# Stick-breaking attention: causal mask added on TensorE, stay factors kept in PSUM, running-product tile shared across key chunks

A Trainium2 kernel in Tile, reviewed for correctness before it was run.

## The reference

~~~python
import math
import jax, jax.numpy as jnp
from jax import lax
import numpy as np
D_MODEL = 1024
BATCH = 1
SEQ = 2048
DEPTH = 1
HEAD_DIM = 64
A_GROUPS = 4
A_WIDTH = A_GROUPS * HEAD_DIM
CHUNK = 128
B_HEADS = 6
B_WIDTH = B_HEADS * HEAD_DIM
DIL_PAIRS = ((128, 1), (512, 4), (2048, 16))
C_HEADS_PER_GROUP = 2
C_GROUPS = len(DIL_PAIRS)
C_HEADS = C_GROUPS * C_HEADS_PER_GROUP
C_WIDTH = C_HEADS * HEAD_DIM
C_DILATIONS = tuple(d for (w, d) in DIL_PAIRS for _ in range(C_HEADS_PER_GROUP))
N_OFFSETS = DIL_PAIRS[0][0] // DIL_PAIRS[0][1] + 1
MIX_WIDTH = A_WIDTH + B_WIDTH + C_WIDTH
IN_WIDTH = 2 * A_WIDTH + 3 * B_WIDTH + 3 * C_WIDTH
Q_BLOCK = 128
D_FF = 2816
CONV_WIDTH = 3
ROPE_THETA = 10000.0
EPS = 1e-6
N_MOD = 6
kernel_name = 'hybrid_sgu_stickbreak_dilated_convffn_adaln'
def _rmsnorm(x, g):
    x32 = x.astype(jnp.float32)
    y = x32 * lax.rsqrt(jnp.mean(x32 * x32, axis=-1, keepdims=True) + EPS)
    return (y * g.astype(jnp.float32)).astype(x.dtype)
def _rope_tables(positions):
    inv_freq = ROPE_THETA ** (-jnp.arange(0, HEAD_DIM, 2, dtype=jnp.float32) / HEAD_DIM)
    ang = positions.astype(jnp.float32)[..., None] * inv_freq
    return jnp.cos(ang)[:, :, None, :], jnp.sin(ang)[:, :, None, :]
def _rope(x, cos, sin):
    x32 = x.astype(jnp.float32)
    x1, x2 = jnp.split(x32, 2, axis=-1)
    return jnp.concatenate([x1 * cos - x2 * sin, x2 * cos + x1 * sin], axis=-1).astype(x.dtype)
def _spatial_gating(u, v, g_sgu, w_sp, b_sp):
    bsz, seq, _ = u.shape
    n_chunks = seq // CHUNK
    u = jax.nn.gelu(u)
    v = jax.nn.gelu(v).reshape(bsz, n_chunks, CHUNK, A_GROUPS, HEAD_DIM)
    v = _rmsnorm(v, g_sgu.reshape(A_GROUPS, HEAD_DIM))
    causal = jnp.tril(jnp.ones((CHUNK, CHUNK), dtype=bool))
    w_causal = jnp.where(causal[None], w_sp, 0.0).astype(v.dtype)
    mixed = jnp.einsum('gts,bnsgc->bntgc', w_causal, v) + b_sp.T[:, :, None].astype(v.dtype)
    return u * mixed.reshape(bsz, seq, A_WIDTH)
def _stick_breaking(q, k, v):
    bsz, seq, n_heads, dh = q.shape
    n_blocks = seq // Q_BLOCK
    scale = dh ** -0.5
    k_pos = jnp.arange(seq)
    q_blocks = q.reshape(bsz, n_blocks, Q_BLOCK, n_heads, dh).transpose(1, 0, 2, 3, 4)
    def one_block(args):
        q_blk, blk = args
        q_pos = blk * Q_BLOCK + jnp.arange(Q_BLOCK)
        before = (k_pos[None, :] < q_pos[:, None])[None, None]
        z = jnp.einsum('bqhd,bkhd->bhqk', q_blk, k).astype(jnp.float32) * scale
        log_beta = jax.nn.log_sigmoid(z)
        log_stay = jnp.where(before, jax.nn.log_sigmoid(-z), 0.0)
        tail = lax.cumsum(log_stay, axis=3, reverse=True) - log_stay
        weight = jnp.where(before, jnp.exp(log_beta + tail), 0.0)
        return jnp.einsum('bhqk,bkhd->bqhd', weight.astype(v.dtype), v)
    out = lax.map(one_block, (q_blocks, jnp.arange(n_blocks)))
    return out.transpose(1, 0, 2, 3, 4).reshape(bsz, seq, n_heads * dh)
def _dilated_window(q, k, v):
    bsz, seq, n_heads, dh = q.shape
    n_blocks = seq // Q_BLOCK
    scale = dh ** -0.5
    dil = jnp.array(C_DILATIONS, dtype=jnp.int32)
    offsets = jnp.arange(N_OFFSETS, dtype=jnp.int32)
    head_idx = jnp.arange(n_heads)[None, None, :]
    q_blocks = q.reshape(bsz, n_blocks, Q_BLOCK, n_heads, dh).transpose(1, 0, 2, 3, 4)
    def one_block(args):
        q_blk, blk = args
        q_pos = blk * Q_BLOCK + jnp.arange(Q_BLOCK, dtype=jnp.int32)
        idx = q_pos[:, None, None] - offsets[None, :, None] * dil[None, None, :]
        valid = idx >= 0
        idx = jnp.maximum(idx, 0)
        k_g = k[:, idx, head_idx, :]
        v_g = v[:, idx, head_idx, :]
        z = jnp.einsum('bqhd,bqmhd->bqhm', q_blk, k_g).astype(jnp.float32) * scale
        z = jnp.where(valid.transpose(0, 2, 1)[None], z, -jnp.inf)
        z_max = jnp.max(z, axis=-1, keepdims=True)
        p = jnp.exp(z - z_max)
        denom = jnp.sum(p, axis=-1)
        o = jnp.einsum('bqhm,bqmhd->bqhd', p.astype(v.dtype), v_g) / denom[..., None]
        return o.astype(q.dtype), z_max[..., 0] + jnp.log(denom)
    o, lse = lax.map(one_block, (q_blocks, jnp.arange(n_blocks)))
    o = o.transpose(1, 0, 2, 3, 4).reshape(bsz, seq, C_GROUPS, C_HEADS_PER_GROUP, dh)
    lse = lse.transpose(1, 0, 2, 3).reshape(bsz, seq, C_GROUPS, C_HEADS_PER_GROUP)
    alpha = jax.nn.softmax(lse, axis=2)
    return (o * alpha[..., None].astype(o.dtype)).reshape(bsz, seq, n_heads * dh)
def _causal_dwconv(h, w, b):
    seq = h.shape[1]
    hp = jnp.pad(h, ((0, 0), (CONV_WIDTH - 1, 0), (0, 0)))
    out = b.astype(h.dtype)
    for i in range(CONV_WIDTH):
        out = out + w[i].astype(h.dtype) * hp[:, i:i + seq]
    return out
def setup_inputs(seed: int = 0) -> dict:
    key = jax.random.key(seed)
    ks = jax.random.split(key, 17)
    f32 = jnp.float32
    def nrm(k, shape, s):
        return jax.random.normal(k, shape, f32) * s
    x = nrm(ks[0], (BATCH, SEQ, D_MODEL), 1.0)
    c = nrm(ks[1], (BATCH, D_MODEL), 1.0)
    offset = jax.random.randint(ks[2], (BATCH, 1), 0, 1024, dtype=jnp.int32)
    positions = jnp.arange(SEQ, dtype=jnp.int32)[None, :] + offset
    w_ada = nrm(ks[3], (DEPTH, D_MODEL, N_MOD * D_MODEL), 0.2 * D_MODEL ** -0.5)
    b_ada = nrm(ks[4], (DEPTH, N_MOD * D_MODEL), 0.02)
    g_mix = 1.0 + nrm(ks[5], (DEPTH, D_MODEL), 0.05)
    w_in = nrm(ks[6], (DEPTH, D_MODEL, IN_WIDTH), D_MODEL ** -0.5)
    g_sgu = 1.0 + nrm(ks[7], (DEPTH, A_WIDTH), 0.05)
    w_sp = nrm(ks[8], (DEPTH, A_GROUPS, CHUNK, CHUNK), CHUNK ** -0.5)
    b_sp = 1.0 + nrm(ks[9], (DEPTH, A_GROUPS, CHUNK), 0.1)
    w_out = nrm(ks[10], (DEPTH, MIX_WIDTH, D_MODEL), MIX_WIDTH ** -0.5)
    g_ffn = 1.0 + nrm(ks[11], (DEPTH, D_MODEL), 0.05)
    w_up = nrm(ks[12], (DEPTH, D_MODEL, 2 * D_FF), D_MODEL ** -0.5)
    conv_w = nrm(ks[13], (DEPTH, CONV_WIDTH, 2 * D_FF), CONV_WIDTH ** -0.5)
    conv_b = nrm(ks[14], (DEPTH, 2 * D_FF), 0.02)
    w_down = nrm(ks[15], (DEPTH, D_FF, D_MODEL), D_FF ** -0.5)
    g_final = 1.0 + nrm(ks[16], (D_MODEL,), 0.05)
    return {'x': x, 'c': c, 'positions': positions, 'w_ada': w_ada, 'b_ada': b_ada,
            'g_mix': g_mix, 'w_in': w_in, 'g_sgu': g_sgu, 'w_sp': w_sp, 'b_sp': b_sp,
            'w_out': w_out, 'g_ffn': g_ffn, 'w_up': w_up, 'conv_w': conv_w,
            'conv_b': conv_b, 'w_down': w_down, 'g_final': g_final}
def reference(x, c, positions, w_ada, b_ada, g_mix, w_in, g_sgu, w_sp, b_sp, w_out,
              g_ffn, w_up, conv_w, conv_b, w_down, g_final):
    bsz, seq, _ = x.shape
    cos, sin = _rope_tables(positions)
    splits = np.cumsum([A_WIDTH, A_WIDTH, B_WIDTH, B_WIDTH, B_WIDTH, C_WIDTH, C_WIDTH]).tolist()
    c_act = jax.nn.silu(c)
    for l in range(DEPTH):
        mod = (c_act @ w_ada[l] + b_ada[l])[:, None, :]
        shift1, scale1, gate1, shift2, scale2, gate2 = jnp.split(mod, N_MOD, axis=-1)
        h = _rmsnorm(x, g_mix[l]) * (1.0 + scale1) + shift1
        proj = h @ w_in[l]
        a_u, a_v, b_q, b_k, b_v, c_q, c_k, c_v = jnp.split(proj, splits, axis=-1)
        y_a = _spatial_gating(a_u, a_v, g_sgu[l], w_sp[l], b_sp[l])
        y_b = _stick_breaking(b_q.reshape(bsz, seq, B_HEADS, HEAD_DIM),
                              b_k.reshape(bsz, seq, B_HEADS, HEAD_DIM),
                              b_v.reshape(bsz, seq, B_HEADS, HEAD_DIM))
        y_c = _dilated_window(_rope(c_q.reshape(bsz, seq, C_HEADS, HEAD_DIM), cos, sin),
                              _rope(c_k.reshape(bsz, seq, C_HEADS, HEAD_DIM), cos, sin),
                              c_v.reshape(bsz, seq, C_HEADS, HEAD_DIM))
        y = jnp.concatenate([y_a, y_b, y_c], axis=-1) @ w_out[l]
        x = x + (1.0 + gate1) * y
        h = _rmsnorm(x, g_ffn[l]) * (1.0 + scale2) + shift2
        up = _causal_dwconv(h @ w_up[l], conv_w[l], conv_b[l])
        gate, val = jnp.split(up, 2, axis=-1)
        x = x + (1.0 + gate2) * ((jax.nn.silu(gate) * val) @ w_down[l])
    return _rmsnorm(x, g_final)
_drawn_inputs = setup_inputs
def setup_inputs(seed=0):
    import zlib
    import numpy as np
    out = dict(_drawn_inputs(seed))
    spreads = {}
    factors = {'g_sgu': 4.9, 'conv_b': 4.254}
    for name, (base, spread) in spreads.items():
        noise = np.random.default_rng([zlib.crc32(name.encode()), seed]).standard_normal(out[name].shape)
        drawn = base * np.exp(spread * noise) if base else spread * noise
        out[name] = __import__('jax').numpy.asarray(drawn.astype(out[name].dtype))
    for name, factor in factors.items():
        out[name] = (out[name] * factor).astype(out[name].dtype)
    return out
~~~

## The kernel before

This version passed the check below.

Parts that the change does not touch are left out, as marked.

~~~python
import concourse.bass as bass
import concourse.tile as tile
from concourse import mybir
from concourse.masks import make_identity
F32 = mybir.dt.float32
F32R = mybir.dt.float32r
BF16 = mybir.dt.bfloat16
I32 = mybir.dt.int32
AF = mybir.ActivationFunctionType
ALU = mybir.AluOpType
AX = mybir.AxisListType
PSUM = bass.MemoryType.PSUM
DRAM = bass.MemoryType.DRAM
P = 128
S = 2048
D = 1024
KB = D // P
T = 1024
NC = S // T
TG = 512
DFF = 2816
NF = DFF // P
EPS = 1e-6
DIL = (1, 4, 16)
NEG = -1.0e30
PI = 3.141592653589793
MAGIC = 12582912.0
# ... lines 28 to 37 left out
class Kernel:
# ... lines 39 to 42 left out
    def pool(self, name, side="left", bufs=1, space=None, waits="tile"):
# ... lines 44 to 50 left out
        return self.tc.alloc_tile_pool(**kw)
# ... lines 52 to 55 left out
    def copy(self, site, out, in_):
# ... lines 57 to 61 left out
        else:
            self.nc.gpsimd.tensor_copy(out, in_)
    def tt(self, site, out, a, b, op):
        eng = self.engine(site)
        (self.nc.vector if eng == "v" else self.nc.gpsimd).tensor_tensor(out=out, in0=a, in1=b, op=op)
# ... lines 67 to 86 left out
    def rstd(self, pool, ms, n, width, tag):
        nc = self.nc
        y = pool.tile([P, width], F32, name="rs_y", tag=tag + "y")
        r = pool.tile([P, width], F32, name="rs_r", tag=tag + "r")
# ... lines 91 to 98 left out
    def constants(self):
# ... lines 100 to 102 left out
        self.ident = c.tile([P, P], F32, name="ident")
        make_identity(nc, self.ident)
        self.ones = c.tile([P, P], F32, name="ones")
        nc.gpsimd.memset(self.ones, 1.0)
        self.cact = c.tile([P, KB], F32, name="cact")
# ... lines 108 to 110 left out
        for m, n in (("1", 2), ("2", 4)):
            t = [c.tile([P, 2 * n], F32, name=f"cols{m}{h}") for h in range(KB // n)]
            self.cols["s" + m], self.cols["a" + m] = [x[:, 0:n] for x in t], [x[:, n:2 * n] for x in t]
    def columns(self, name, rows):
        nc = self.nc
        n = sum(r.shape[0] for r in rows) // P
        t = self.p1.tile([n, P], F32, name="rows", tag="tmp2")
# ... lines 118 to 122 left out
        ps = self.ps.tile([P, n], F32, name="rows_ps", tag="av")
        nc.tensor.transpose(ps, t, self.ident[0:n, 0:n])
        c = self.cp.tile([P, n], F32, name=name)
        nc.vector.tensor_copy(c, ps)
        return c
    def band(self):
        nc = self.nc
        self.mask = self.pa.tile([P, 2 * P], F32, name="mask")
# ... lines 131 to 135 left out
    def ada_first(self, q):
        nc, i = self.nc, self.i
        acc = self.pa.tile([P, 512], F32, name="ada_acc", tag="excl")
        for k in range(0, KB, 2):
            pool, tag = ((self.p1, "cs"), (self.pa, "q"))[k // 2 % 2]
            t = pool.tile([P, 2, 2, 256], F32, name="wada", tag=tag)
# ... lines 142 to 147 left out
        ps = self.ps.tile([P, 4], F32, name="ada_ps", tag="tr")
# ... lines 149 to 160 left out
    def ada_rest(self, part):
        nc, i = self.nc, self.i
        acc = self.pa.tile([P, D], F32, name="ada_acc2", tag="khat")
        for k in range(KB):
            t = self.pa.tile([P, D], F32, name="wada2", tag="wh")
            self.load(t, i["w_ada"][0, k * P:(k + 1) * P, part * D:(part + 1) * D])
            self.accumulate(acc, t, k)
        if part in (2, 5):
            d = self.dr.tile([P, D], F32, name=f"gate_acc{part}")
            self.load(d, acc)
            return d
        ps = self.ps.tile([P, KB], F32, name="ada_ps2", tag="av")
# ... lines 173 to 182 left out
    def gate_tile(self, pool, pspool, pstag, part, acc_dram, tmptag, tag=None, tmppool=None):
        nc = self.nc
        g = pool.tile([P, D], F32, name=f"gate{part}", tag=tag or f"gate{part}")
        self.load(g, self.i["b_ada"][0, part * D:(part + 1) * D].partition_broadcast(P))
        acc = (tmppool or pool).tile([P, D], F32, name="gacc", tag=tmptag)
        self.load(acc, acc_dram)
        for nh in range(2):
            sl = slice(nh * 512, (nh + 1) * 512)
            ps = pspool.tile([P, 512], F32, name="gate_ps", tag=pstag)
# ... lines 192 to 194 left out
    def norm_rows(self, pool, rows, tiles, junkpool, junktag, site="lnx"):
        nc = self.nc
        xs = []
        ss = pool.tile([P, 4], F32, name="ln_ss", tag="lns")
        for n, tile_of in tiles:
# ... lines 200 to 202 left out
            for j in range(n):
                junk = junkpool.tile([P, D], BF16, name="ln_junk", tag=junktag)
# ... lines 205 to 213 left out
    def norm_cols(self, pool, pspool, pstag, xs, a, s, hi, lo, ks=range(KB), sites=("lnt", "hlo")):
        nc = self.nc
        n = a[0].shape[1]
        for k in ks:
            ps = pspool.tile([P, TG], F32, name="ln_ps", tag=pstag)
            for j in range(4):
                nc.tensor.transpose(ps[:, j * P:(j + 1) * P], xs[j][:, k * P:(k + 1) * P], self.ident)
            tmp = pool.tile([P, TG], F32, name="ln_tmp", tag="tmp2")
# ... lines 222 to 227 left out
            self.tt(sites[1], lo[k], tmp, hi[k].bitcast(F32), ALU.subtract)
    def norm_group(self, pool, pspool, pstag, src, c, tg, a, s, hT, tiles, between=None, junk=None):
        r0 = c * T + tg * TG
        xs = self.norm_rows(pool, lambda m: src(r0 + m * P), tiles, *(junk or (pool, "tmp2")))
# ... lines 232 to 234 left out
    def act_tiles(self, pool, name, tg):
        return [[pool.tile([P, TG], F32R, name=f"{name}{e}", tag=f"{name}{e}{k}_{tg}") for k in range(KB)] for e in "hl"]
    def in_weights(self, pieces, half, rows=range(2), tiles=None, raws=None, sites=("whi", "wlo")):
        h, l = tiles or [self.p1.tile([P, 4, 256], F32R, name=n, tag=n) for n in ("whi", "wlo")]
        pool, tag = raws or (self.p1, "wraw")
        for r in rows:
            raw = pool.tile([P, 2, 256], F32, name="wraw", tag=tag)
# ... lines 242 to 247 left out
    def unit_t(self, c, hT, pieces, done, halves):
        w = [self.in_weights(pieces, half) for half in range(2)]
        hh, hl = hT
        for fb in range(2):
            st = self.p1.tile([P, 2, T], F32R if halves else F32, name="stage", tag="s8")
            for tg in range(2):
                ps = self.ps.tile([P, TG], F32, name="gm")
# ... lines 255 to 279 left out
    def unit_v(self, c, hT, pieces, done, after={}):
        whl = [self.in_weights(pieces, half) for half in range(2)]
        hh, hl = hT
        for tp in range(4):
            ps = self.ps.tile([P, 2, 256], F32, name="gmv", tag="gm")
# ... lines 285 to 296 left out
    def rope_const(self):
        nc, c = self.nc, self.cp
        row = self.p1.tile([1, P], F32, name="rope_row", tag="rope_row")
        for f in range(32):
            nc.gpsimd.memset(row.rearrange("a (b f) -> a b f", f=32)[:, :, f:f + 1], 10000.0 ** (-2.0 * f / 64.0))
        ps = self.ps.tile([P, 1], F32, name="rope_ps", tag="av")
        nc.tensor.transpose(ps, row, self.ident[0:1, 0:1])
        self.invf = c.tile([P, 1], F32, name="invf")
        nc.vector.tensor_copy(self.invf, ps)
        self.sign = c.tile([P, 1], F32, name="sign")
        for b in range(4):
            nc.gpsimd.memset(self.sign[b * 32:(b + 1) * 32], -1.0 if b % 2 == 0 else 1.0)
        self.halfpi = c.tile([P, 1], F32, name="halfpi")
        nc.gpsimd.memset(self.halfpi, PI / 2.0)
    def rope_tables(self, c):
        nc = self.nc
        tmp = self.p1.tile([P, 2, T], F32, name="pos", tag="s8")
        pi = tmp[:, 0].bitcast(I32)
        self.load(pi, self.i["positions"][0, c * T:(c + 1) * T].partition_broadcast(P))
        sin = self.p1.tile([P, T], F32, name="sin", tag="cs")
        cos = self.p1.tile([P, T], F32, name="cos", tag="cs")
        nc.vector.tensor_copy(sin, pi)
        nc.vector.tensor_scalar(out=sin, in0=sin, scalar1=self.invf, scalar2=None, op0=ALU.mult)
        n = tmp[:, 1]
        nc.vector.tensor_scalar(out=n, in0=sin, scalar1=1.0 / (2.0 * PI), scalar2=MAGIC, op0=ALU.mult, op1=ALU.add)
        nc.vector.tensor_scalar(out=n, in0=n, scalar1=MAGIC, scalar2=None, op0=ALU.subtract)
        for part in _two_pi_parts():
            nc.vector.scalar_tensor_tensor(out=sin, in0=n, scalar=-part, in1=sin, op0=ALU.mult, op1=ALU.add)
        nc.vector.tensor_scalar(out=sin, in0=sin, scalar1=3.1415925, scalar2=-3.1415925, op0=ALU.min, op1=ALU.max)
        nc.vector.scalar_tensor_tensor(out=cos, in0=sin, scalar=-1.0, in1=sin, op0=ALU.mult, op1=ALU.max)
        nc.scalar.activation(cos, cos, AF.Sin, bias=self.halfpi, scale=-1.0)
        nc.scalar.activation(sin, sin, AF.Sin, scale=self.sign)
        return cos, sin
    def rotate(self, c, st, cos, sin, d, dst):
        x, sw = st[:, 0], st[:, 1]
        for b in range(4):
            self.load(sw[b * 32:(b + 1) * 32], x[(b ^ 1) * 32:(b ^ 1) * 32 + 32])
        self.tt("rot1", x, x, cos, ALU.mult)
        self.tt("rot2", sw, sw, sin, ALU.mult)
        o = self.p1.tile([P, 2, T], F32R, name="rot", tag="s8")
        L, y = T // d, o[:, 1].bitcast(F32)
        self.tt("rot3", y.rearrange("p (r i) -> p r i", r=d), x.rearrange("p (i r) -> p r i", r=d),
                sw.rearrange("p (i r) -> p r i", r=d), ALU.add)
        self.split(o[:, 0], o[:, 1], y, "rothi", "rotlo")
# ... lines 341 to 344 left out
    def sgu_const(self):
        nc, i, c = self.nc, self.i, self.p1
        self.wsp_hi = c.tile([P, 4, P], F32R, name="wsp_hi")
        self.wsp_lo = c.tile([P, 4, P], F32R, name="wsp_lo")
        w = self.p1.tile([P, 4, P], F32, name="wsp", tag="tmp2")
        self.load(w, i["w_sp"][0].rearrange("g t s -> t g s"))
        ps = self.ps.tile([P, 4, P], F32, name="wsp_ps", tag="tr")
        for g in range(4):
            nc.tensor.transpose(ps[:, g, :], w[:, g, :], self.ident)
        wt = self.p1.tile([P, 4, P], F32, name="wspt", tag="tmp2")
        nc.vector.tensor_copy(wt, ps)
        nc.gpsimd.affine_select(out=wt, in_=wt, pattern=[[0, 4], [1, P]], compare_op=ALU.is_ge, fill=0.0, base=0,
                                channel_multiplier=-1)
        self.split(self.wsp_hi, self.wsp_lo, wt, "v", "v")
        self.bsp = c.tile([P, 4], F32, name="bsp")
        self.load(self.bsp, i["b_sp"][0].rearrange("g t -> t g"))
        self.gsgu = c.tile([P, 256], F32, name="gsgu")
        self.load(self.gsgu, i["g_sgu"][0].partition_broadcast(P))
    def sgu(self, c, tg, u, v, spare):
# ... lines 364 to 367 left out
        sq = spare.rearrange("p n (g e) -> p (n g) e", e=64)
        self.tt("sgu1", sq, vg, vg, ALU.mult)
        ms = self.p1.tile([P, 16], F32, name="sgu_ms", tag="sgu_ms")
        nc.vector.tensor_reduce(out=ms, in_=sq, axis=AX.X, op=ALU.add)
        r = self.rstd(self.p1, ms, 64, 16, "sgu")
        nc.vector.tensor_tensor(out=vg, in0=vg, in1=r.unsqueeze(2).broadcast_to([P, 16, 64]), op=ALU.mult)
        self.tt("sgu2", v, v, self.gsgu.unsqueeze(1).broadcast_to([P, 4, 256]), ALU.mult)
        vs = self.p1.tile([P, 2, 4, 256], F32R, name="vs", tag="s8")
        vh, vl = vs[:, 0], vs[:, 1]
        self.split(vh, vl, v, "sguhi", "sgulo")
        for g2 in range(2):
            ps = self.ps.tile([P, 2, 4, 64], F32, name="mix_ps", tag="tr")
            for e in range(2):
                g = g2 * 2 + e
                cs = slice(g * 64, (g + 1) * 64)
                nc.tensor.matmul(ps[:, e], self.wsp_hi[:, g, :], vh[:, :, cs], start=True, stop=False)
                nc.tensor.matmul(ps[:, e], self.wsp_hi[:, g, :], vl[:, :, cs], start=False, stop=False)
                nc.tensor.matmul(ps[:, e], self.wsp_lo[:, g, :], vh[:, :, cs], start=False, stop=True)
            for e in range(2):
                g = g2 * 2 + e
                cs = slice(g * 64, (g + 1) * 64)
                nc.vector.scalar_tensor_tensor(out=u[:, :, cs], in0=ps[:, e], scalar=self.bsp[:, g:g + 1],
                                               in1=u[:, :, cs], op0=ALU.add, op1=ALU.mult)
        for fb in range(2):
            ps = self.ps.tile([P, 4, P], F32, name="ya_ps", tag="tr")
            for n in range(4):
                nc.tensor.transpose(ps[:, n, :], u[:, n, fb * P:(fb + 1) * P], self.ident)
            st = self.p1.tile([P, 4, P], F32, name="ya_st", tag="tmp2")
            self.copy("ya", st, ps)
            self.load(self.yT[fb][c][:, tg * TG:(tg + 1) * TG], st.rearrange("p n q -> p (n q)"))
    def head_keys(self, src):
        kk = self.pa.tile([P, T], F32, name="khat")
        if len(src.shape) == 2:
            self.load(kk, src)
        else:
            for e in range(2):
                self.load(kk[64 * e:64 * e + 64], src[e])
        return kk.bitcast(F32R)
    def head_queries(self, src):
        q = self.pa.tile([P, 2, 512], F32, name="q")
# ... lines 408 to 410 left out
    def head_values(self, loads):
        v = self.pa.tile([P, 8, P], F32, name="vhat")
# ... lines 413 to 415 left out
    def fold(self, out, av, n):
        t = self.pa.tile([64, 512], F32, name="fold", tag="fold")
        self.copy("fold", t[:, :n], av[64:128])
        self.nc.vector.tensor_tensor(out=out, in0=av[0:64], in1=t[:, :n], op=ALU.add)
    def stick_const(self):
        self.stay = []
        for k in range(3):
            t = self.pa.tile([P, 513], F32, name=f"stay{k}")
            self.nc.gpsimd.memset(t, 1.0)
            self.stay.append(t)
        self.stay_i = 0
    def stick(self, h, c):
        nc = self.nc
        pair, row = h // 2, (h % 2) * 64
        u, col = h // 4, (h % 4) * P
        khat, vhat = [], []
        for cc in range(c + 1):
            khat.append(self.head_keys(self.bk[pair][cc][h % 2].rearrange("q p t -> (q p) t")))
            vhat.append(self.head_values(lambda v: [(v, self.vd[u][cc][:, col:col + P]
                                                     .rearrange("(b p) f -> p b f", p=P))]))
        for g in range(4 * c, 4 * c + 4):
            go = (g % 4) * 256
            if g % 2 == 0:
                q1, q2 = self.head_queries(self.bq[pair][c][h % 2][:, :, go:go + 512])
                av2 = self.ps.tile([P, 512], F32, name="av", tag="av")
            qo = (g % 2) * 256
            av = av2[:, qo:qo + 256]
            carry = [None, None]
            top = g // 2
            for kc in range(top, -1, -1):
                wh = self.pa.tile([P, 4, 256], F32R, name="wh", tag="wh")
                wl = self.pa.tile([P, 4, 256], F32R, name="wl", tag="wl")
                nbs = []
                for j in range(2):
                    diag = kc == top
                    nb = (2 * g + j) % 4 + 1 if diag else 4
                    nbs.append(nb)
                    n, o = nb * P, 512 - nb * P
                    kk = khat[kc // 2][:, (kc % 2) * 512:]
                    z = self.ps.tile([P, 512], F32, name="z", tag="z")
                    nc.tensor.matmul(z[:, :n], q1[:, qo + j * P:qo + (j + 1) * P], kk[:, :n], start=True, stop=False)
                    nc.tensor.matmul(z[:, :n], q2[:, qo + j * P:qo + (j + 1) * P], kk[:, :n], start=False, stop=True)
                    s = self.stay[self.stay_i]
                    self.stay_i = (self.stay_i + 1) % len(self.stay)
                    b = self.pa.tile([P, 512], F32, name="beta", tag="beta")
                    nc.scalar.activation(s[:, o:512], z[:, :n], AF.Sigmoid, scale=-0.125)
                    nc.scalar.activation(b[:, o:512], z[:, :n], AF.Sigmoid, scale=0.125)
                    if diag:
                        for t, fill in ((s, 1.0), (b, 0.0)):
                            nc.gpsimd.affine_select(out=t[:, 384:512], in_=t[:, 384:512], pattern=[[-1, P]],
                                                    compare_op=ALU.is_gt, fill=fill, base=0, channel_multiplier=1)
                    x = self.pa.tile([P, 513], F32, name="excl", tag="excl")
                    sr = s[:, o:513][:, ::-1]
                    nc.vector.tensor_tensor_scan(x[:, o:513][:, ::-1], sr, sr, 1.0 if diag else carry[j],
                                                 op0=ALU.mult, op1=ALU.bypass)
                    carry[j] = x[:, o:o + 1]
                    self.tt("beta", b[:, o:512], b[:, o:512], x[:, o + 1:513], ALU.mult)
                    tr = self.ps.tile([P, 4, P], F32, name="tr", tag="tr")
                    for e in range(nb):
                        nc.tensor.transpose(tr[:, e, :], b[:, o + e * P:o + (e + 1) * P], self.ident)
                    js = slice(j * P, (j + 1) * P)
                    self.copy("whi_s", wh[:, :nb, js], tr[:, :nb, :])
                    self.tt("v", wl[:, :nb, js], tr[:, :nb, :], wh[:, :nb, js].bitcast(F32), ALU.subtract)
                ops = [(0, 0, wh)]
                if nbs[1] > nbs[0]:
                    ops += [(nbs[0], P, wh), (nbs[0], P, wl)]
                for e in range(1, nbs[0]):
                    ops += [(e, 0, wh), (e, 0, wl)]
                ops.append((0, 0, wl))
                for m, (e, q0, w) in enumerate(ops):
                    last = nc.tensor.matmul(av[:, q0:256], vhat[kc // 2][:, (kc % 2) * 4 + e, :], w[:, e, q0:256],
                                            start=(kc == top and m == 0), stop=(kc == 0 and m == len(ops) - 1))
                yield last.ins, sum(nbs) / 8.0
            if g % 2 == 1:
                ys = self.pa.tile([64, 512], F32, name="ys", tag="ys")
                self.fold(ys, av2, 512)
                self.load(self.yT[2 + pair][c][row:row + 64, go - 256:go + 256], ys)
    def dilated(self, h):
        nc = self.nc
# ... lines 495 to 498 left out
        def vloads(gg):
# ... lines 500 to 509 left out
            return f
        khat, vhat = [], []
        for gg in range(2):
            khat.append(self.head_keys(self.ck[pair][h % 2, :, :, gg * T:(gg + 1) * T]))
            vhat.append(self.head_values(vloads(gg)))
        stat = self.pa.tile([P, 16, 2], F32, name="stat", tag="stat")
        mx = self.pa.tile([P, 16], F32, name="mx", tag="mx")
        per = 16 // d
        for g in range(8):
            if g % 2 == 0:
                q1, q2 = self.head_queries(self.cq[pair][h % 2, :, :, g * 256:g * 256 + 512])
            qo = (g % 2) * 256
            z = self.ps.tile([P, 2, 256], F32, name="zc", tag="z")
            e = self.pa.tile([P, 2, 256], F32, name="ec", tag="beta")
            for j in range(2):
                blk = 2 * g + j
                first = blk % per == 0
                qs = slice(qo + j * P, qo + (j + 1) * P)
                qa, qb = q1[:, qs], q2[:, qs]
                own = khat[blk // 8][:, (blk % 8) * P:(blk % 8 + 1) * P]
                if first:
                    spans = [(slice(P, 2 * P), own)]
                elif blk % 8 == 0:
                    spans = [(slice(0, P), khat[blk // 8 - 1][:, 7 * P:8 * P]), (slice(P, 2 * P), own)]
                else:
                    spans = [(slice(0, 2 * P), khat[blk // 8][:, (blk % 8 - 1) * P:(blk % 8 + 1) * P])]
                for sl, kk in spans:
                    nc.tensor.matmul(z[:, j, sl], qa, kk, start=True, stop=False)
                    nc.tensor.matmul(z[:, j, sl], qb, kk, start=False, stop=True)
                ks = slice(P, 2 * P) if first else slice(0, 2 * P)
                nc.vector.tensor_tensor_reduce(e[:, j, ks], z[:, j, ks], self.mask[:, ks], 0.125, -3.0e38,
                                               ALU.add, ALU.max, stat[:, blk, 0:1])
            nc.vector.tensor_scalar(out=mx[:, 2 * g:2 * g + 2], in0=stat[:, 2 * g:2 * g + 2, 0], scalar1=-1.0,
                                    scalar2=None, op0=ALU.mult)
            tr = self.ps.tile([P, 4, P], F32, name="trc", tag="tr")
            for j in range(2):
                blk = 2 * g + j
                first = blk % per == 0
                ks = slice(P, 2 * P) if first else slice(0, 2 * P)
                nc.scalar.activation(e[:, j, ks], e[:, j, ks], AF.Exp, bias=mx[:, blk:blk + 1],
                                     accum_out=stat[:, blk, 1:2])
                for m in ((1,) if first else (0, 1)):
                    nc.tensor.transpose(tr[:, 2 * j + m, :], e[:, j, m * P:(m + 1) * P], self.ident)
            wh = self.pa.tile([P, 4, P], F32R, name="whc", tag="wh")
            wl = self.pa.tile([P, 4, P], F32R, name="wlc", tag="wl")
            if (2 * g) % per and (2 * g + 1) % per:
                parts = [slice(0, 4)]
            elif (2 * g) % per == 0 and (2 * g + 1) % per == 0:
                parts = [slice(1, 4, 2)]
            else:
                parts = [slice(1, 4)]
            for sl in parts:
                self.copy("whi_d", wh[:, sl, :], tr[:, sl, :])
                self.tt("v", wl[:, sl, :], tr[:, sl, :], wh[:, sl, :].bitcast(F32), ALU.subtract)
            if g % 2 == 0:
                av2 = self.ps.tile([P, 512], F32, name="avc", tag="av")
            av = av2[:, qo:qo + 256]
            kb = 2 * g
            if per == 1:
# ... lines 569 to 571 left out
            for ops in sets:
                for n, (k, j, m, o) in enumerate(ops):
                    for x, w in enumerate((wh, wl)):
                        nc.tensor.matmul(av[:, j * P:(j + m) * P], vhat[k // 8][:, k % 8, :], w[:, o:o + m, :],
                                         start=(n == 0 and x == 0), stop=(n == len(ops) - 1 and x == 1))
            if g % 2 == 1:
                ys = self.pa.tile([64, 512], F32, name="ys", tag="ys")
                self.fold(ys, av2, 512)
                self.load(self.yc[pair][row:row + 64, (g // 2) * 512:(g // 2 + 1) * 512], ys)
        sd = self.statd[h]
        if d == 1:
# ... lines 583 to 588 left out
    def dilated_scales(self):
        nc = self.nc
        t = self.pa.tile([P, 512], F32, name="stats", tag="beta")
# ... lines 592 to 610 left out
    def out_weights(self, acc):
        g1 = self.gate_tile(self.po, self.ps, "gm", 2, acc, "x4", "yraw")
        self.wo_hi, self.wo_lo = [], []
        for k in range(KB):
            raw = self.po.tile([P, D], F32, name="woraw", tag="x4")
            self.load(raw, self.i["w_out"][0, k * P:(k + 1) * P, :])
            self.tt("wom", raw, raw, g1, ALU.mult)
            h = self.po.tile([P, D], F32R, name=f"wo_hi{k}")
            l = self.po.tile([P, D], F32R, name=f"wo_lo{k}")
# ... lines 620 to 623 left out
    def out_proj(self, c, ks=tuple(range(KB)), first=True):
        nc = self.nc
        for tq in range(4):
            o = tq * 256
            t0 = c * T + o
            y = self.po.tile([P, len(ks), 256], F32, name="yraw")
            for m, k in enumerate(ks):
# ... lines 631 to 634 left out
                sc = self.po.tile([P, 256], F32, name="yscale", tag="ysc")
                raw = self.po.tile([P, 256], F32, name="ycraw", tag="ysc")
# ... lines 637 to 642 left out
            for j in range(2):
                row = t0 + j * P
                yh = self.po.tile([P, len(ks), P], F32R, name="yh")
                yl = self.po.tile([P, len(ks), P], F32R, name="yl")
                self.split(yh, yl, y[:, :, j * P:(j + 1) * P], "yhi", "ylo")
                x = self.po.tile([P, D], F32, name="xo")
                x2 = self.x2[row // 256][j * P:(j + 1) * P]
                self.load(x, self.i["x"][0, row:row + P, :] if first else x2)
                for nh in range(2):
                    ns = slice(nh * 512, (nh + 1) * 512)
                    ps = self.ps.tile([P, 512], F32, name="op", tag="gm")
# ... lines 654 to 657 left out
    def ffn_const(self):
# ... lines 659 to 663 left out
        self.halo = self.cp.tile([P, 2 * NF, 2], F32, name="halo")
        nc.gpsimd.memset(self.halo, 0.0)
    def up_weights(self, blk):
        h = self.pw.tile([P, KB, P], F32R, name="wuh")
        l = self.pw.tile([P, KB, P], F32R, name="wul")
        for r in range(2):
            raw = self.pw.tile([P, 4, P], F32, name="wuraw")
# ... lines 671 to 674 left out
    def down_weights(self, f):
        raw = self.pf.tile([P, D], F32, name="wdraw")
        self.load(raw, self.i["w_down"][0, f * P:(f + 1) * P, :])
        self.tt("wdm", raw, raw, self.g2, ALU.mult)
        h = self.pf.tile([P, D], F32R, name="wdh")
        l = self.pf.tile([P, D], F32R, name="wdl")
        self.split(h, l, raw, "wdhi", "wdlo")
        return h, l
    def up_group(self, c, hT, blk, tg, w, last):
        nc = self.nc
        ps = self.fps.tile([P, TG], F32, name="up")
        self.mm3(ps, [(w[0][:, k, :], w[1][:, k, :], hT[0][tg][k], hT[1][tg][k]) for k in range(KB)])
        u = self.pf.tile([P, TG + 2], F32, name="upc")
        nc.gpsimd.tensor_copy(u[:, 0:2], self.halo[:, blk, :] if tg == 0 else last[:, TG:TG + 2])
        self.copy("upc", u[:, 2:], ps)
        t = self.pf.tile([P, TG], F32, name="cv")
# ... lines 691 to 697 left out
    def ffn(self, c, hT, acc, first, hooks, done):
        nc = self.nc
        held = []
        for f in range(NF):
# ... lines 702 to 704 left out
            if hold:
                gx = self.pn.tile([P, 4, TG], F32R, name="gx", tag="fx")
            gs = []
            for tg in range(2):
# ... lines 709 to 714 left out
                else:
                    gh = self.pf.tile([P, TG], F32R, name="gh")
                    gl = self.pf.tile([P, TG], F32R, name="gl")
# ... lines 718 to 726 left out
            for t in range(T // P):
                js = slice((t % 4) * P, (t % 4 + 1) * P)
                for nh in range(2):
                    ns = slice(nh * 512, (nh + 1) * 512)
                    ps = self.fps.tile([P, 512], F32, name="dn")
# ... lines 732 to 755 left out
    def run(self):
# ... lines 757 to 762 left out
        self.bq, self.bk = [[[dr.tile([2, 2, 64, T], F32, name=f"{n}{p}{c}") for c in range(NC)] for p in range(3)]
                            for n in ("bq", "bk")]
        self.cq, self.ck = [[dr.tile([2, 2, 64, S], F32, name=f"{n}{p}") for p in range(3)] for n in ("cq", "ck")]
        self.vd = [[dr.tile([T, 4 * P], F32, name=f"vd{u}{c}") for c in range(NC)] for u in range(3)]
        self.yT = [[dr.tile([P, T], F32, name=f"yT{k}{c}") for c in range(NC)] for k in range(5)]
        self.yc = [dr.tile([P, S], F32, name=f"yc{p}") for p in range(3)]
        self.statd = [dr.tile([S, 2], F32, name=f"stat{h}") for h in range(6)]
        self.scd = [dr.tile([S], F32, name=f"scd{h}") for h in range(6)]
        self.x2 = [dr.tile([256, D], F32, name=f"x2_{t}") for t in range(S // 256)]
# ... lines 772 to 775 left out
        def h_rows(c, tg):
            if c == 0 and tg == 1:
                tiles = [(1, lambda s, d, n, w=w: self.pa.tile(s, d, n, w)) for w in ("wh", "wl", "wh", "q")]
            else:
                tiles = [(1 if w == "cs" else 2, lambda s, d, n, w=w: self.p1.tile(s, d, n, w))
# ... lines 781 to 789 left out
        V_COLS = ([(0, 1280, 256)], [(0, 1536, 128), (128, 2432, 128)], [(0, 2560, 256)])
# ... lines 791 to 799 left out
        banks = [self.ps.tile([P, TG], F32, name="gm", tag=tag) for tag in ("gm", "gm", "gm", "z")]
        vbanks = [self.ps.tile([P, 2, 256], F32, name="gmv", tag=tag) for tag in ("z", "av")]
        for q in range(4):
            self.ada_first(q)
            half = q // 2
            for p in range(3):
                if q % 2 == 0:
                    w[p].append([pool.tile([P, 4, 256], F32R, name=n, tag=t) for n, (pool, t) in
# ... lines 808 to 820 left out
        def v_done(u, c):
            sts = []
            def done(tp, ps):
                if tp % 2 == 0:
                    sts.append(self.p1.tile([P, 4, 4, P], F32R, name="vst", tag="s8"))
# ... lines 826 to 834 left out
        def qk_store(p, fb, tg, ps):
            st = self.p1.tile([P, 2, TG], F32R, name="stage", tag="s8")
# ... lines 837 to 846 left out
        def units(c, hT):
            def b_qk(p):
# ... lines 849 to 852 left out
                return self.unit_t(c, hT, qk_cols(p), done, True)
            def c_qk(p, cs):
                def done(fb, st):
                    self.rotate(c, st, cs[0], cs[1], DIL[p], (self.cq if fb == 0 else self.ck)[p])
                return self.unit_t(c, hT, [(0, 1664 + p * P, P), (P, 2048 + p * P, P)], done, False)
            def v(u, after={}):
                return self.unit_v(c, hT, V_COLS[u], v_done(u, c), after)
            def a():
                uv = {}
                def done_for(name):
                    def done(tp, ps):
                        tg = tp // 2
                        if (name, tg) not in uv:
                            uv[name, tg] = (self.p1.tile([P, 4, 256], F32, name="u", tag="cs") if name == "u" else
                                            self.p1.tile([P, 2, 4, 256], F32, name="v", tag="s8"))
                        t = uv[name, tg] if name == "u" else uv[name, tg][:, 0]
                        self.copy("uc", t[:, (tp % 2) * 2:(tp % 2) * 2 + 2, :], ps)
                        if name == "v" and tp % 2 == 1:
                            self.sgu(c, tg, uv["u", tg], t, uv[name, tg][:, 1])
                    return done
# ... lines 873 to 877 left out
        for tp in range(2, 4):
            ps = self.ps.tile([P, 2, 256], F32, name="gmv", tag="gm")
            self.v_part(ps, w[2], hT[0], tp, range(KB))
            v_store(tp, ps)
        for p in range(2):
            for fb in range(2):
                ps = self.ps.tile([P, TG], F32, name="gm")
# ... lines 885 to 891 left out
        ada = {}
        xs = None
        gT = [[None, None], [None, None]]
        def g_group(c, tg, pspool, pstag):
            gT[0][tg], gT[1][tg] = self.act_tiles(self.pn if tg == 0 else self.pf, "g", tg)
            self.norm_group(self.pn, pspool, pstag, x2_rows, c, tg, self.cols["a2"], self.cols["s2"], gT,
                            [(2, lambda s, d, n: self.pn.tile(s, d, n, "fx"))] * 2)
        aside = []
        def work(units, what, n, c):
# ... lines 901 to 903 left out
            if what == "cqk":
                return c_qk(n, cs)
            if what == "v":
                return v(n)
# ... lines 908 to 913 left out
            return self.out_proj(1, EARLY)
        def finish(names=None):
            while aside and (names is None or any(x[0] in names for x in aside)):
                for _ in aside.pop(0)[1]:
                    pass
        for c, order in enumerate(ORDER):
            u = units(c, hT[c])
            for token in order.split():
# ... lines 922 to 924 left out
                if token != name:
                    aside.append((f"{name}{c}", work(u, what, n, c)))
                elif what in ("st", "sx"):
                    cc = c if what == "st" else 0
                    finish([f"bqk{n // 2}{cc}", f"v{n // 4}{cc}"])
                    credit = 0.0
                    for ins, size in self.stick(n, cc):
                        credit += size * RATE[cc]
                        if aside and credit > 0.0:
                            with tc.issue_after(ins):
                                while aside and credit > 0.0:
                                    cost = next(aside[0][1], None)
                                    if cost is None:
                                        aside.pop(0)
                                    else:
                                        credit -= cost
                elif what in ("bqk", "cqk", "v", "a", "wout", "op", "oa"):
                    for _ in work(u, what, n, c):
                        pass
                    if behind:
                        behind.__exit__(None, None, None)
                        behind = None
                elif what == "vh":
                    finish()
                    if xs is None:
                        xs = h_rows(1, 0)
                    xs2 = []
                    def middle():
                        h_cols(1, 0, xs)
                        xs2.append(h_rows(1, 1))
                    for _ in u[2](n, {1: middle, 3: lambda: h_cols(1, 1, xs2[0])}):
                        pass
                elif what == "hr":
                    xs = h_rows(1, 0)
                elif what == "rope":
                    cs = self.rope_tables(c)
                elif what == "ada":
                    with tc.issue_after(self.stored.ins):
# ... lines 963 to 968 left out
                elif what == "rel":
# ... lines 970 to 972 left out
                    self.ps = _Bufs(self.pool("ps2", space=PSUM), {**BUFS, "gm": 2, "tr": 3})
                    self.po = _Bufs(self.pool("po"), BUFS)
                elif what == "free":
                    finish()
                    self.pa.release()
                    self.pw = _Bufs(self.pool("pw", side="right"), BUFS)
                    self.pn = _Bufs(self.pool("pn", side="right"), BUFS)
        g2acc = ada[5]
        g_group(0, 0, self.ps, "tr")
        for _ in self.out_proj(1, tuple(k for k in range(KB) if k not in EARLY), False):
            pass
        self.po.release()
        self.ps.release()
        self.fps = _Bufs(self.pool("fps", space=PSUM), BUFS)
        self.pf = _Bufs(self.pool("pf"), BUFS)
        g_group(0, 1, self.fps, "dn")
        for c in range(NC):
            acc = [self.pf.tile([P, D], F32, name="acc", tag=f"acc{t}") for t in range(8)]
            gfin = ss = None
            def first():
                if c == 0:
                    self.g2 = self.gate_tile(self.pf, self.fps, "dn", 5, g2acc, "fx", tmppool=self.pn)
                for t in range(8):
                    self.load(acc[t], self.x2[c * 4 + t // 2][(t % 2) * P:(t % 2 + 1) * P])
            def done(t, nh):
                nonlocal gfin, ss
                if t == 0 and nh == 0:
                    gfin = self.pn.tile([P, D], F32, name="gfin", tag="fx")
                    self.load(gfin, i["g_final"].partition_broadcast(P))
                if nh == 0:
                    ss = self.pf.tile([P, 2], F32, name="fs")
                junk = self.pn.tile([P, 512], BF16, name="fjunk", tag="tmp2")
# ... lines 1005 to 1008 left out
            if c + 1 < NC:
                hooks = {tg: (lambda tg=tg: g_group(c + 1, tg, self.fps, "dn")) for tg in range(2)}
            self.ffn(c, gT, acc, first, hooks, done)
        self.pf.release()
# ... lines 1013 to 1017 left out
ENGINES = {"whi0": "a", "wlo0": "pppv", "lnt0": "a", "hlo0": "pppv", "lnt": "va", "lnx00": "avv", "lnx01": "aav", "lnx10": "v", "lnx11": "v", "lnx": "va", "hlo": "pvv", "whi": "v", "wlo": "pvv", "qkhi": "avv", "qklo": "v", "cqk": "a", "rot1": "ppv", "rot2": "pv", "rot3": "v", "rothi": "aav", "rotlo": "pvv", "sgu1": "pv", "sgu2": "p", "sguhi": "ap", "sgulo": "ppv", "ya": "aaav", "fold": "a", "beta": "p", "whi_s": "a", "whi_d": "avv", "wom": "v", "wohi": "aav", "wolo": "pv", "ysc": "pv", "yhi": "av", "ylo": "pv", "wuhi": "v", "wulo": "pvv", "wdm": "p", "wdhi": "av", "wdlo": "ppv", "upc": "av", "gv": "pppv", "ghi": "ap", "glo": "ppv", "vhi": "av", "vlo": "v", "uc": "v"}
BUFS = {"gm": 3, "z": 2, "tr": 2, "av": 1, "wraw": 2, "whi": 3, "wlo": 3, "s8": 3, "cs": 2, "tmp2": 2, "khat": 3, "vhat": 2, "q": 2, "beta": 4, "excl": 4, "wh": 2, "wl": 2, "fold": 1, "ys": 1, "x4": 2, "yraw": 2, "ysc": 4, "yh": 2, "yl": 2, "xo": 3, "wuraw": 4, "wul": 3, "wuh": 3, "wdraw": 2, "fx": 2, "up": 3, "dn": 5, "wdh": 2, "wdl": 2, "upc": 3, "cv": 3, "gh": 4, "gl": 4, "fs": 4, "fry": 2, "frr": 2}
WOUT = 6
EARLY = (0, 1, 5, 6, 7)
RATE = (0.354, 3.21)
ORDER = ("st1 rope st3 st0 ada5 st2 cqk1 cqk2 ada3 cqk0 a ada4 v2 ~bqk2 hr0 vh1 st4",
         "ada2 v1 rope cqk0 dil0 cqk1 v2 sx5 cqk2 dil3 dil5 bqk0 dil2 ~v0 dil1 dil4 bqk2 ~a ~bqk1 scales rel wout ~op0 st1 st5 st4 st0 st3 ~oa st2 free")
class _Bufs:
    def __init__(self, pool, bufs):
        self.p, self.b = pool, bufs
    def tile(self, shape, dtype, name, tag=None):
        tag = tag or name
        return self.p.tile(shape, dtype, name=name, tag=tag, bufs=self.b.get(tag, 1))
    def release(self):
        self.p.release()
_INS = ["x", "c", "positions", "w_ada", "b_ada", "g_mix", "w_in", "g_sgu", "w_sp", "b_sp", "w_out", "g_ffn", "w_up",
        "conv_w", "conv_b", "w_down", "g_final"]
def kernel(**inputs):
    import numpy as np
    import concourse.bacc as bacc
    from concourse.bass_utils import run_bass_kernel_spmd
    nc = bacc.Bacc("TRN2", target_bir_lowering=False, num_devices=1)
    arrays, aps = {}, {}
    for name in _INS:
        a = np.ascontiguousarray(inputs[name])
        arrays[f"in_{name}_dram"] = a
        aps[name] = nc.dram_tensor(f"in_{name}_dram", a.shape, mybir.dt.from_np(a.dtype), kind="ExternalInput").ap()
    out = nc.dram_tensor("out_0_dram", (1, S, D), F32, kind="ExternalOutput").ap()
    with tile.TileContext(nc, schedule_with_timeline_sim=True) as tc:
        Kernel(tc, aps, out).run()
    r = run_bass_kernel_spmd(nc, [arrays], core_ids=[0])
    return r.results[0]["out_0_dram"]
~~~

## The change

The change takes work off GpSimd and SBUF in the stick-breaking heads. The causal mask becomes one extra matmul, an identity times a 0/-1e30 triangle, added into the score bank, so both sigmoids come out already masked. The stay probabilities overwrite the scores in PSUM and feed the reverse scan directly. The exclusive product then lives in one 1025-wide tile per query block, whose halves alternate from chunk to chunk so that the carry usually sits next to the half being read. The PSUM slot freed from `tr` in the second pool goes to `z`.

~~~diff
--- before.py
+++ after.py
@@ -417,14 +417,17 @@
         t = self.pa.tile([64, 512], F32, name="fold", tag="fold")
         self.copy("fold", t[:, :n], av[64:128])
         self.nc.vector.tensor_tensor(out=out, in0=av[0:64], in1=t[:, :n], op=ALU.add)
     def stick_const(self):
-        self.stay = []
-        for k in range(3):
-            t = self.pa.tile([P, 513], F32, name=f"stay{k}")
-            self.nc.gpsimd.memset(t, 1.0)
-            self.stay.append(t)
-        self.stay_i = 0
+        nc = self.nc
+        self.ident_r = self.pa.tile([P, P], F32R, name="ident_r")
+        nc.gpsimd.tensor_copy(self.ident_r, self.ident)
+        self.after = self.pa.tile([P, P], F32R, name="after")
+        t = self.pa.tile([P, P], F32, name="after_t", tag="fold")
+        nc.gpsimd.memset(t, 0.0)
+        nc.gpsimd.affine_select(out=t, in_=t, pattern=[[-1, P]], compare_op=ALU.is_gt, fill=NEG, base=0,
+                                channel_multiplier=1)
+        nc.gpsimd.tensor_copy(self.after, t)
     def stick(self, h, c):
         nc = self.nc
         pair, row = h // 2, (h % 2) * 64
         u, col = h // 4, (h % 4) * P
@@ -439,41 +442,43 @@
                 q1, q2 = self.head_queries(self.bq[pair][c][h % 2][:, :, go:go + 512])
                 av2 = self.ps.tile([P, 512], F32, name="av", tag="av")
             qo = (g % 2) * 256
             av = av2[:, qo:qo + 256]
-            carry = [None, None]
             top = g // 2
+            excl = [None, None]
             for kc in range(top, -1, -1):
                 wh = self.pa.tile([P, 4, 256], F32R, name="wh", tag="wh")
                 wl = self.pa.tile([P, 4, 256], F32R, name="wl", tag="wl")
                 nbs = []
+                diag = kc == top
+                x0 = 512 if (top - kc) % 2 == 0 else 0
                 for j in range(2):
-                    diag = kc == top
                     nb = (2 * g + j) % 4 + 1 if diag else 4
                     nbs.append(nb)
-                    n, o = nb * P, 512 - nb * P
+                    n = nb * P
                     kk = khat[kc // 2][:, (kc % 2) * 512:]
+                    qs = slice(qo + j * P, qo + (j + 1) * P)
                     z = self.ps.tile([P, 512], F32, name="z", tag="z")
-                    nc.tensor.matmul(z[:, :n], q1[:, qo + j * P:qo + (j + 1) * P], kk[:, :n], start=True, stop=False)
-                    nc.tensor.matmul(z[:, :n], q2[:, qo + j * P:qo + (j + 1) * P], kk[:, :n], start=False, stop=True)
-                    s = self.stay[self.stay_i]
-                    self.stay_i = (self.stay_i + 1) % len(self.stay)
+                    nc.tensor.matmul(z[:, :n], q1[:, qs], kk[:, :n], start=True, stop=False)
+                    if diag:
+                        nc.tensor.matmul(z[:, n - P:n], self.ident_r, self.after, start=False, stop=False)
+                    nc.tensor.matmul(z[:, :n], q2[:, qs], kk[:, :n], start=False, stop=True)
                     b = self.pa.tile([P, 512], F32, name="beta", tag="beta")
-                    nc.scalar.activation(s[:, o:512], z[:, :n], AF.Sigmoid, scale=-0.125)
-                    nc.scalar.activation(b[:, o:512], z[:, :n], AF.Sigmoid, scale=0.125)
+                    nc.scalar.activation(b[:, :n], z[:, :n], AF.Sigmoid, scale=0.125)
+                    nc.scalar.activation(z[:, :n], z[:, :n], AF.Sigmoid, scale=-0.125)
                     if diag:
-                        for t, fill in ((s, 1.0), (b, 0.0)):
-                            nc.gpsimd.affine_select(out=t[:, 384:512], in_=t[:, 384:512], pattern=[[-1, P]],
-                                                    compare_op=ALU.is_gt, fill=fill, base=0, channel_multiplier=1)
-                    x = self.pa.tile([P, 513], F32, name="excl", tag="excl")
-                    sr = s[:, o:513][:, ::-1]
-                    nc.vector.tensor_tensor_scan(x[:, o:513][:, ::-1], sr, sr, 1.0 if diag else carry[j],
+                        excl[j] = self.pa.tile([P, 1025], F32, name="excl", tag="excl")
+                    x = excl[j]
+                    before = 1.0 if diag else x[:, 512 - x0:513 - x0]
+                    nc.vector.tensor_tensor_scan(x[:, x0:x0 + n][:, ::-1], z[:, :n][:, ::-1], b[:, :n][:, ::-1], before,
                                                  op0=ALU.mult, op1=ALU.bypass)
-                    carry[j] = x[:, o:o + 1]
-                    self.tt("beta", b[:, o:512], b[:, o:512], x[:, o + 1:513], ALU.mult)
+                    if not diag and x0:
+                        nc.gpsimd.tensor_copy(x[:, 1024:1025], before)
+                    m = n - 1 if diag else n
+                    self.tt("beta", b[:, :m], b[:, :m], x[:, x0 + 1:x0 + 1 + m], ALU.mult)
                     tr = self.ps.tile([P, 4, P], F32, name="tr", tag="tr")
                     for e in range(nb):
-                        nc.tensor.transpose(tr[:, e, :], b[:, o + e * P:o + (e + 1) * P], self.ident)
+                        nc.tensor.transpose(tr[:, e, :], b[:, e * P:(e + 1) * P], self.ident)
                     js = slice(j * P, (j + 1) * P)
                     self.copy("whi_s", wh[:, :nb, js], tr[:, :nb, :])
                     self.tt("v", wl[:, :nb, js], tr[:, :nb, :], wh[:, :nb, js].bitcast(F32), ALU.subtract)
                 ops = [(0, 0, wh)]
@@ -969,9 +974,9 @@
                 elif what == "rel":
                     finish()
                     self.p1.release()
                     self.ps.release()
-                    self.ps = _Bufs(self.pool("ps2", space=PSUM), {**BUFS, "gm": 2, "tr": 3})
+                    self.ps = _Bufs(self.pool("ps2", space=PSUM), {**BUFS, "gm": 2, "z": 3})
                     self.po = _Bufs(self.pool("po"), BUFS)
                 elif what == "free":
                     finish()
                     self.pa.release()
@@ -1015,9 +1020,9 @@
         self.pw.release()
         self.dr.release()
         self.cp.release()
 ENGINES = {"whi0": "a", "wlo0": "pppv", "lnt0": "a", "hlo0": "pppv", "lnt": "va", "lnx00": "avv", "lnx01": "aav", "lnx10": "v", "lnx11": "v", "lnx": "va", "hlo": "pvv", "whi": "v", "wlo": "pvv", "qkhi": "avv", "qklo": "v", "cqk": "a", "rot1": "ppv", "rot2": "pv", "rot3": "v", "rothi": "aav", "rotlo": "pvv", "sgu1": "pv", "sgu2": "p", "sguhi": "ap", "sgulo": "ppv", "ya": "aaav", "fold": "a", "beta": "p", "whi_s": "a", "whi_d": "avv", "wom": "v", "wohi": "aav", "wolo": "pv", "ysc": "pv", "yhi": "av", "ylo": "pv", "wuhi": "v", "wulo": "pvv", "wdm": "p", "wdhi": "av", "wdlo": "ppv", "upc": "av", "gv": "pppv", "ghi": "ap", "glo": "ppv", "vhi": "av", "vlo": "v", "uc": "v"}
-BUFS = {"gm": 3, "z": 2, "tr": 2, "av": 1, "wraw": 2, "whi": 3, "wlo": 3, "s8": 3, "cs": 2, "tmp2": 2, "khat": 3, "vhat": 2, "q": 2, "beta": 4, "excl": 4, "wh": 2, "wl": 2, "fold": 1, "ys": 1, "x4": 2, "yraw": 2, "ysc": 4, "yh": 2, "yl": 2, "xo": 3, "wuraw": 4, "wul": 3, "wuh": 3, "wdraw": 2, "fx": 2, "up": 3, "dn": 5, "wdh": 2, "wdl": 2, "upc": 3, "cv": 3, "gh": 4, "gl": 4, "fs": 4, "fry": 2, "frr": 2}
+BUFS = {"gm": 3, "z": 2, "tr": 2, "av": 1, "wraw": 2, "whi": 3, "wlo": 3, "s8": 3, "cs": 2, "tmp2": 2, "khat": 3, "vhat": 2, "q": 2, "beta": 4, "excl": 3, "wh": 2, "wl": 2, "fold": 1, "ys": 1, "x4": 2, "yraw": 2, "ysc": 4, "yh": 2, "yl": 2, "xo": 3, "wuraw": 4, "wul": 3, "wuh": 3, "wdraw": 2, "fx": 2, "up": 3, "dn": 5, "wdh": 2, "wdl": 2, "upc": 3, "cv": 3, "gh": 4, "gl": 4, "fs": 4, "fry": 2, "frr": 2}
 WOUT = 6
 EARLY = (0, 1, 5, 6, 7)
 RATE = (0.354, 3.21)
 ORDER = ("st1 rope st3 st0 ada5 st2 cqk1 cqk2 ada3 cqk0 a ada4 v2 ~bqk2 hr0 vh1 st4",
~~~

## The check

The check is the build for the chip, then a run in the instruction-level simulator with its race detector on. The run must end, and the outputs must be finite and agree with the reference within bounds. The ways it can end:

A. it passes
B. a data race: two accesses to the same memory (SBUF, PSUM or DRAM) that nothing orders, a PSUM bank conflict among them
C. a semaphore race: a wait that different increments can meet, or an increment or clear that is not ordered with a wait and can change what the wait sees
D. deadlock or hang: instructions wait on each other for ever, whether the build finds the cycle, the simulator stops, or the run times out
E. NaN or inf turns up in an output or on the way
F. wrong values: finite, but they differ from the reference by more than the check allows
G. a read of memory that was never written or still holds another tile's data, or an access out of bounds
H. the build refuses the kernel: no space, an operand or instruction that the hardware rules do not allow, or a check of the builder such as low-precision accumulation
I. the chip stops the program with an error

## The review, before the run

**Running-product tile (least trusted).** `g` reaches 7, so `top` is at most 3 and `x0` runs through 512, 0, 512, 0.
- Diagonal chunk: the scan writes x[512:512+n]. The multiply takes `m = n - 1` columns, x[513:512+n], all written. For n=128 that is 513..639. The skipped last column is key 127 of the diagonal block, where p-127 > 0 never holds, so beta there is already 0.
- Second chunk: `before` is x[512], the diagonal chunk's full product. The scan writes x[0:512]; the multiply reads x[1:513], whose last element is that carry.
- Third chunk: `before` is x[0] and the scan writes x[512:1024]. `nc.gpsimd.tensor_copy(x[:, 1024:1025], before)` supplies the last element of x[513:1025].
- Fourth chunk: as the second, with x[512] rewritten by the third.

The pointer scalar never lies inside the scan's output. The third scan overwrites x[512], which the second multiply reads. The fourth overwrites x[0], which the Pool copy reads. Both are ordinary write-after-read pairs on one tile, so Tile orders them.

**Slots.** Two `excl` tiles live through a whole `kc` loop, with 3 slots. The next group's j=0 takes the third; its j=1 waits for the old j=0 tile, whose last reader is an earlier multiply. By then every `z` and `beta` tile of the old group has its slot, since first writes keep code order. No cycle forms. `ada_first` shares the tag but takes one accumulator per call.

**PSUM.** The second pool is gm 2 + z 3 + tr 2 + av 1 = 8 banks; the first stays at 3+2+2+1. `tr` at 2 already served this code in the first pool. A `z` slot is now held until the scan, and its next user begins with `start=True`.

**Accumulation group.** The q1 matmul starts and writes [:n]. The mask adds to [n-P:n] with `start=False`, and q2 adds to [:n] and stops. All ranges are subsets of what the first wrote, in one bank, and overlap keeps them in order. The Trainium skill's PSUM page says such matmuls add wherever the bit is set, which holds here. The `av` group already mixes ranges this way.

**Mask values.** `affine_select` keeps 0 where p-i > 0 and otherwise fills -1e30, the same predicate as before. Identity as lhsT returns the triangle with query on partitions. Products 0·(-1e30) are zero, so unmasked scores are unchanged. Masked scores give sigmoid(-1.25e29)=0 and sigmoid(+1.25e29)=1, the old fills. All inputs are finite.

**In-place sigmoid.** `b` is computed from `z` before `z` is overwritten, both on ScalarE in order, and the PSUM write is fp32.

**Scan operands.** `z` is data0 and `b` is data1. Only one tensor input is in PSUM, as the Trainium skill's PSUM page requires of VectorE. With `op1=ALU.bypass`, data1 is read but has no effect; `b[:, :n]` is fully written by then. The old call passed the same tensor twice, so it proved nothing about operand roles. The usual form, op0 of data0 with the state, is the one needed. Pool's in-place multiply on `b` waits for the scan.

**Dtypes and constants.** GpSimd copies into F32R already occur (`"ghi": "ap"`). A 128-column F32R moving operand already occurs in the `av` matmuls. `after_t` is [128,128] in the `fold` tag beside [64,512], and `tmp2` already mixes partition counts. `self.ident` must exist before `stick_const` runs; the call site is not shown, but the constants are basic setup.

**Space.** Old: 7 × 2052 = 14364 bytes per partition. New: 3 × 4100 + 2 × 512 = 13324.

**Uninitialised reads.** Transposes read b[:, :nb·128], covered by the sigmoid. `wh` and `wl` are handled as before.

**What remains.** The doubts are the unseen lines (another `excl` user, the `stick_const` call site) and how the simulator evaluates sigmoid at ±1e29.

A 89%, B 2%, C 1%, D 2%, E 1%, F 2%, G 1%, H 2%, I 0%.
Forecast: A.

## The result

The version passed the check. It also gave the right result on a Trainium2 chip.

## Why

The run passed and the chip agreed, so the question is what holds each risky place together.

**Halves of `x`.** In one `g`, `x0` runs 512, 0, 512, 0 from the diagonal chunk down.
- The diagonal scan leaves its full product in x[512], and the second chunk takes it as `before = x[:, 512 - x0:513 - x0]`. That scan fills x[0:512], so the multiply's range x[1:513] ends on the carry without a copy.
- The third chunk has no such neighbour. `nc.gpsimd.tensor_copy(x[:, 1024:1025], before)` puts x[0] at the end of x[513:1025].
- Only `g` of 4 or more has `top` of at least 2, so only `c == 1` needs that copy. Without it those blocks would read a column that nothing in `stick` writes, while the `c == 0` blocks would still be right.

The fourth scan overwrites x[0], which the Pool copy read. The third overwrites x[512], which the second multiply read. These are accesses to one tile, which Tile tracks, so each later scan waits.

**Last diagonal column.** `m = n - 1 if diag else n` stops before x[512+n], which the diagonal scan does not write. The skipped beta belongs to key 127, where p-127 > 0 never holds, so it is 0 from the mask alone. With `m = n` the multiply would read past the scan's output.

**Mask inside the score group.** The q1 matmul opens all of [:n] with `start=True`; the mask and q2 use `start=False` on subsets of those columns. The Trainium skill's PSUM page says a first-matmul flag clears the bits of the whole bank over the written quadrants. Had the mask carried `start=True`, q2 would on the chip have overwritten q1's scores outside [n-P:n] instead of adding, with no error raised there.

**Mask values.** `ident_r` is symmetric, so the product is the triangle itself, query on partitions and key on columns. The fill -1e30 becomes -1.25e29 and +1.25e29 inside the sigmoids, which give 0 and 1, the fills of the old `affine_select`. NEG is finite; with minus infinity, the zeros of the identity would have produced NaN.

**In-place sigmoid.** `b` is computed from `z` one line before `z` is overwritten. In the other order, `b` would be a sigmoid of a sigmoid: finite and wrong. The output dtype is fp32, which meets the 4-byte rule for PSUM writes from ScalarE.

**Scan.** `z` in PSUM is data0 and `b` in SBUF is data1, so only one tensor input is in PSUM. The old call passed one tensor for both. The correct values now show that data0 carries the factors and that bypass ignores data1.

**Slots and banks.** Two `excl` tiles live through a `kc` loop, and there are three slots. In code order, the old group's last j=0 multiply precedes the next group's j=1 scan. That scan is the waiter; the holder, the old tile, needs nothing from it. With one slot, the j=1 scan of the diagonal chunk would wait for the j=0 tile, which later chunks still read, while the j=1 tiles stuck behind that scan hold `z` slots that those later chunks need: with `top` at 3, a cycle. The second PSUM pool totals gm 2, z 3, tr 2, av 1, which is 8 banks.

**Not settled.** Each slip named above is not run. No timing is shown, so whether the change saves time is open. The left-out lines, including the call of `stick_const`, are known only to work in the runs reported.

## On a chip

A simulator pass leaves open the real `has_written` bits, the rounding of float32r operands at -1e30, the ScalarE table at arguments near 1e29, and any bank collision that the race detector does not model. Here the version also gave the right result on a Trainium2 chip, so none of these spoiled the result for the inputs that ran. Other inputs are not run.

## The review in hindsight

The forecast was right. The deciding step was following `x0` through 512, 0, 512, 0 and matching every multiply range against the columns written: x[513:512+n], x[1:513], then x[513:1025] with the Pool copy supplying the end. That closed the uninitialised-read and carry questions together.

Two steps were thinner than the verdict. "The usual form, op0 of data0 with the state, is the one needed" was taken as known, although the review itself said the old call "proved nothing about operand roles"; the run, not the code, settled it. The slot argument said "first writes keep code order" of `z` and `beta` at the moment an `excl` tile waits, while that order is given only within a tag. It can be repaired: the new j=1 scan reads its own `z` and `beta`, and each of those comes after all of the old group's tiles in its own tag.

## What to carry to other kernels

When a running product moves into a shared buffer whose halves alternate, list for each trip the columns written, the carry column, and the columns read, until the pattern repeats; the first trip and the first return to a half are the first places to look for a missing column. When a matmul is inserted into an open accumulation group, check that it carries no start flag and, where it must add, that its columns lie inside what the group has already written, since on the chip a stray flag silently clears the whole bank's bits over the quadrants it writes. When a tile's life grows from one trip to a whole loop, count the tiles alive at once against the slots again.
